# A change to a kernel

A Trainium2 kernel in raw Bass. Each change is traced through the code before it is run; then its result is given, and at the end why.

## The inputs

From the reference program:

~~~python
D_MODEL = 1024
BATCH = 1
SEQ = 256
DEPTH = 1
HEAD_DIM = 64
N_MOBA_HEADS = 6
N_DIFF_HEADS = 6
N_SB_HEADS = 6
DIFF_QK_DIM = HEAD_DIM // 2
MOBA_BLOCK = 256
MOBA_TOPK = 3
MOBA_Q_CHUNK = 64
Q_BLOCK = 128
D_FF = 2816
N_BRANCH = 3
LN_EPS = 1e-5
SUBLN_EPS = 1e-5
MOBA_W = N_MOBA_HEADS * HEAD_DIM
DIFF_QK_W = N_DIFF_HEADS * 2 * DIFF_QK_DIM
DIFF_V_W = N_DIFF_HEADS * HEAD_DIM
SB_W = N_SB_HEADS * HEAD_DIM
IN_SIZES = (MOBA_W, MOBA_W, MOBA_W, DIFF_QK_W, DIFF_QK_W, DIFF_V_W, SB_W, SB_W, SB_W, N_BRANCH * D_MODEL)
N_IN = 3 * MOBA_W + 2 * DIFF_QK_W + DIFF_V_W + 3 * SB_W + N_BRANCH * D_MODEL
F32 = jnp.float32
DEPTH_2 = 2
N_A_LAYERS = DEPTH_2 // 2
N_B_LAYERS = DEPTH_2 - N_A_LAYERS
CONV_WIDTH = 3
N_HEADS = 16
HEAD_DIM_2 = D_MODEL // N_HEADS
N_KV_GROUPS = 4
HEADS_PER_GROUP = N_HEADS // N_KV_GROUPS
CMP_BLOCK = 32
CMP_STRIDE = 16
CMP_HIDDEN = 4 * HEAD_DIM_2
SEL_BLOCK = 64
N_SELECT = 16
WINDOW = 512
N_KV_SLOTS = 6
QUERY_CHUNK = 32
EPS = 1e-6
def setup_inputs(seed=0):
    out = dict(first_inputs(seed))
    for name, value in second_inputs(seed + 1).items():
        if name != "x":
            out[name + "_2"] = value
    return out
def setup_inputs(seed=0):
    import zlib
    import numpy as np
    out = dict(_drawn_inputs(seed))
    spreads = {}
    factors = {'b_gate': 8.0,
     'diff_lambda': 3.325,
     'diff_subln_g': 8.0,
     'ffn_norm_2': 3.505,
     'kv_norm_2': 8.0,
     'cmp_pos_2': 2.876,
     'cmp_b1_2': 41.066,
     'k_norm_2': 8.0,
     'q_norm_2': 8.0}
    for name, (base, spread) in spreads.items():
        noise = np.random.default_rng([zlib.crc32(name.encode()), seed]).standard_normal(out[name].shape)
        drawn = base * np.exp(spread * noise) if base else spread * noise
        out[name] = __import__('jax').numpy.asarray(drawn.astype(out[name].dtype))
    for name, factor in factors.items():
        out[name] = (out[name] * factor).astype(out[name].dtype)
    return out
~~~

## The kernel

This version passes the check below. Parts that the changes do not touch are left out, as marked.

~~~python
from contextlib import ExitStack
import concourse.bass as bass
from concourse import mybir
F32 = mybir.dt.float32
F32R = mybir.dt.float32r
BF16 = mybir.dt.bfloat16
ALU = mybir.AluOpType
ACT = mybir.ActivationFunctionType
AX = mybir.AxisListType
P = 128
D = 1024
KC = D // P
S = 256
NT = S // P
# ... lines 15 to 21 left out
HD = 64
# ... lines 23 to 30 left out
DIFF_SCALE = 32.0 ** -0.5
MASKED = -1e30
N_CMP = 15
GROUPS = 4
PER_GROUP = 4
# ... lines 36 to 38 left out
CONV_W, POS, CMP_B, Q_NORM, K_NORM, SUBLN, ROWS = 0, 24, 56, 60, 61, 64, 65
# ... lines 40 to 45 left out
def two_block_kernel(nc, t, out):
# ... lines 47 to 50 left out
    with ExitStack() as ctx:
        def sb(name, shape, dt=F32):
            return ctx.enter_context(nc.sbuf_tensor(name, shape, dt))
        def sem(name):
            return ctx.enter_context(nc.semaphore(name))
# ... lines 56 to 62 left out
        z_sb = sb("z_sb", [P, NT, D])
        xT = sb("xT", [P, KC, 2, S], F32R)
        xT_hi, xT_lo = xT[:, :, 0, :], xT[:, :, 1, :]
# ... lines 66 to 75 left out
        ident = sb("ident", [P, P])
        ident_b = sb("ident_b", [P, P], BF16)
        cols = sb("cols", [P, 80])
        bank = [ctx.enter_context(nc.psum_tensor(f"bank{i}", [P, 512], F32)) for i in range(8)]
        Y = [[bank[2], bank[3]], [bank[6], bank[7]]]
# ... lines 81 to 100 left out
        k_cmp = sb("k_cmp", [P, 2, 2 * 16])
        key_n = sb("key_n", [P, 2, NT, S])
        kc_n = sb("kc_n", [GROUPS * 16, 2 * HD])
        v_cmp = sb("v_cmp", [P, GROUPS, PER_GROUP * HD])
        xc_hi, xc_lo, hid_row, cmp_w2, hid, hid_v, key_sq, key_ms, cmp_bias, kc_sq, kc_ms = layer_memory([
            ("xc_hi", [P, 2, XC], F32R), ("xc_lo", [P, 2, XC], F32R),
            ("hid_row", [CMP_ROWS, 2, CMP_HID], F32),
            ("cmp_w2", [P, 2, 2, HD], F32), ("hid", [P, 2, 2, GROUPS * 16], F32),
            ("hid_v", [P, 2, GROUPS, PER_GROUP, 32], F32),
            ("key_sq", [P, 2, NT, S], F32), ("key_ms", [P, 2, 2, NT * GROUPS], F32),
            ("cmp_bias", [P, 2, 2], F32), ("kc_sq", [GROUPS * 16, HD], F32),
            ("kc_ms", [GROUPS * 16, 4], F32)])
        NQ = D // HD
        wg, wg_hi, wg_lo, branch_gate, q_ms, qT, sel_p, sel_pT, cmp_p, cmp_pT, cmp_mask, cmp_valid, cmp_row, sel_max, sel_sum, \
            sel_coef, sel_add = layer_memory([
                ("wg", [P, KC, 3 * NQ], F32), ("wg_hi", [P, KC, 3 * NQ], F32R), ("wg_lo", [P, KC, 3 * NQ], F32R),
                ("branch_gate", [P, NT, 3 * NQ], F32), ("q_ms", [P, 2, 2, NQ], F32),
                ("qT", [P, 2, PER_GROUP, S], F32),
                ("sel_p", [P, 2, 3, 512], F32), ("sel_pT", [P, 2, 3, 512], F32),
                ("cmp_p", [P, NT, NQ, 32], F32), ("cmp_pT", [P, NT, GROUPS, P], F32),
                ("cmp_mask", [P, NT, 16], F32), ("cmp_valid", [P, NT, 16], F32), ("cmp_row", [P, 2, NT, NQ], F32),
# ... lines 122 to 127 stand in the diff
            ("hT_hi", [P, FC, S], F32R), ("hT_lo", [P, FC, S], F32R),
            ("silu", [P, NT, 256], F32), ("h", [P, NT, 256], F32)])
        conv_v, conv_a, conv_c, conv_y, _, yT_hi, yT_lo, conv_b = layer_memory([
            ("conv_v", [P, KC, S + 2], F32), ("conv_a", [P, KC, S], F32), ("conv_c", [P, 2, 512], F32),
            ("conv_y", [P, 2, 512], F32), ("y_pad", [P, 16], F32), ("yT_hi", [P, KC, S], F32R), ("yT_lo", [P, KC, S], F32R),
# ... lines 133 to 194 left out
        keyT_psum = sem("keyT_psum")
        keys_ready = sem("keys_ready")
        values_ready = sem("values_ready")
        loaded_wg = sem("loaded_wg")
        wg_high = sem("wg_high")
# ... lines 200 to 206 stand in the diff
        q_rstd = sem("q_rstd")
        q_normed = sem("q_normed")
        qT_psum = sem("qT_psum")
        qT_ready = sem("qT_ready")
        cmp_masks = sem("cmp_masks")
        cmp_scored = sem("cmp_scored")
        cmp_shifted = sem("cmp_shifted")
        cmp_exped = sem("cmp_exped")
        cmp_weighted = sem("cmp_weighted")
# ... lines 216 to 222 stand in the diff
        sel_weighed = sem("sel_weighed")
        selT_psum = sem("selT_psum")
        selT_act = sem("selT_act")
        selT_dve = sem("selT_dve")
        sel_out = sem("sel_out")
        attended = sem("attended")
# ... lines 229 to 282 left out
        def normed_at(n, tt, which=None):
# ... lines 284 to 288 left out
        MOBA, DIFF, STICK = range(3)
# ... lines 290 to 322 left out
        UNITS = 2 * GROUPS
        Q_IN = [[0, 1], [6, 7]]
        Q_T = [[1, 2], [6, 7]]
        SCORES = [[3, 4, 5], [0, 1, 2]]
        CMP_OUT = [6, 7]
# ... lines 328 to 345 left out
        def _(sp):
# ... lines 347 to 377 left out
            for n, kind in enumerate(phases):
                s0 = first_slab[n]
                if kind == FFN:
# ... lines 381 to 391 left out
                    if n == 0:
                        for at, src in ((CONV_W, t["conv_w_2"][0].rearrange("w (k p) -> (w k) p", p=P)),
                                        (POS, t["cmp_pos_2"].rearrange("a (c q) d -> (a c) (q d)", q=2)),
                                        (CMP_B, t["cmp_b1_2"].rearrange("a (b p) -> (a b) p", p=P))):
                            sp.dma_start(z_sb[at:at + src.shape[0], 0, 0:P], src).then_inc(loaded_rows, 16)
                        for at, src in ((Q_NORM, t["q_norm_2"]), (K_NORM, t["k_norm_2"]), (SUBLN, t["diff_subln_g"])):
                            for twice in range(2):
                                sp.dma_start(z_sb[at:at + src.shape[0], 0, twice * HD:(twice + 1) * HD], src).then_inc(loaded_rows, 16)
                        sp.dma_start(z_sb[:, 1, 0:P], t["diff_lambda"][0].rearrange("a d -> (a d)").partition_broadcast(P)).then_inc(loaded_lam, 16)
# ... lines 401 to 480 left out
            def step(ins):
                made[0] += 1
                ins.then_inc(pool_step, 1)
                pool.wait_ge(pool_step, made[0])
# ... lines 485 to 538 left out
        def _(act):
# ... lines 540 to 574 left out
            for n, kind in enumerate(phases):
                s0 = first_slab[n]
                if kind == MIXER:
                    def tile_out(tile):
                        what = TILES[tile]
                        if what[0] in QKV:
                            _, blocks, first = QKV[what[0]]
                            act.wait_ge(slab_used, s0 + MIX_SLABS.index((tile, 1)) + 1)
                            for i in range(blocks // 2):
# ... lines 584 to 588 left out
                                nc.scalar.activation(qk[:, at:first + 2 * i + 2, :], src, ACT.Copy,
                                                     scale=HD ** -0.5 if queries else 1.0).then_inc(pair_read[tile % 2], 1)
# ... lines 591 to 601 left out
                    def logs_of(u):
# ... lines 603 to 607 left out
                        nc.scalar.activation(p, p, ACT.Exp, scale=-1.0).then_inc(logs, 1)
                        act.wait_ge(logs, k + 2)
                        nc.scalar.activation(p, p, ACT.Ln, bias=1.0).then_inc(logs, 1)
                    def weights_of(u):
                        b = u // HEADS
                        if b == STICK:
                            p = prob[:, u % 2, :]
                            act.wait_ge(score_read, u + 1)
                            nc.scalar.activation(p, p, ACT.Exp).then_inc(prob_ready, 1)
                            return
                        scale = HD ** -0.5 if b == MOBA else DIFF_SCALE
# ... lines 619 to 627 left out
                    def transposed(u):
# ... lines 629 to 631 left out
                        nc.scalar.activation(probT[:, u % 2, :], bank[6][:, 0:BW], ACT.Copy).then_inc(probT_ready, 1)
                    def pair_out(p, src):
# ... lines 634 to 636 left out
                        nc.scalar.activation(oT_hi[:, p % BC, :], src, ACT.Copy).then_inc(oT_high, 1)
                    def pair_begins(p):
# ... lines 639 to 644 left out
                        nc.scalar.activation(o_f, bank[7][:, 0:S], ACT.Copy).then_inc(o_copied, 1)
                        act.wait_ge(o_copied, k + 1)
                        nc.scalar.activation(ms_d, o_f, ACT.Square).then_inc(o_square, 1)
                    def pair_roots(p):
# ... lines 649 to 652 left out
                        nc.scalar.activation(o_root, o_root, ACT.Exp, scale=-0.5).then_inc(o_rstd, 1)
# ... lines 654 to 687 left out
                if kind == CONV:
                    split_to(s0 + 4)
                    for half in range(2):
                        act.wait_ge(slab_used, s0 + 2 * half + 2)
# ... lines 692 to 695 left out
                    for j in range(4):
# ... lines 697 to 701 left out
                        nc.scalar.activation(conv_c[:, j % 2, :], bank[4 * (j % 2)][:], ACT.Copy).then_inc(conv_c_ready, 1)
                        split_to(k + 1 + LEAD)
                        act.wait_ge(conv_y_ready, j + 1)
                        nc.scalar.activation(yT_hi[:, 2 * j:2 * j + 2, :], conv_y[:, j % 2, :].rearrange("p (k m) -> p k m", k=2),
                                             ACT.Copy).then_inc(yT_high, 1)
                    boundary(n)
                if kind == KV:
                    split_to(s0 + 4)
                    act.wait_ge(xc_zero, 1)
                    nc.scalar.activation(tokens_of(xc_hi)[:, :, GROUPS, 0:32:2], cols[:, POS:POS + 32].rearrange("p (a c) -> p a c", a=2),
                                         ACT.Copy).then_inc(xc_high, 1)
# ... lines 713 to 715 left out
                    def keys_out(slot, used):
# ... lines 717 to 720 left out
                        for tt in range(NT):
                            nc.scalar.activation(v[:, tt, :], bank[2 * slot + tt][:, S:2 * S], ACT.Copy).then_inc(values_ready, 1)
# ... lines 723 to 725 left out
                    for kv in range(2):
                        for gp in range(2):
                            src = bank[4 + kv][HD * gp:HD * (gp + 1), :].rearrange("p (b m) -> p b m", b=2)
                            for on in range(2):
                                nc.scalar.activation(tokens_of(xc_hi)[HD * on:HD * (on + 1), kv, gp:GROUPS:2, 0:S - on], src[:, :, on:S],
                                                     ACT.Copy).then_inc(xc_high, 1)
# ... lines 732 to 735 left out
                    def hidden_out(kv):
                        act.wait_ge(slab_used, s0 + 8 + 2 * kv)
                        nc.scalar.activation(hid_row[:, kv, :], bank[6 + kv][0:CMP_ROWS, 0:CMP_HID], ACT.Copy).then_inc(hid_rows, 1)
# ... lines 739 to 752 left out
                    nc.scalar.activation(kc_sq[:], bank[6][0:GROUPS * 16, 0:HD], ACT.Square, accum_out=kc_ms[:, 0:1]).then_inc(kc_squared, 1)
                if kind == NSA:
                    act.wait_ge(loaded_wg, 16)
                    nc.scalar.activation(wg_hi[:], wg[:], ACT.Copy).then_inc(wg_high, 1)
                    def squares(j, tt):
# ... lines 758 to 761 left out
                        nc.scalar.activation(z_sb[:, tt, 512 * j:512 * (j + 1)], bank[Q_IN[j][tt]][:], ACT.Square).then_inc(q_squared, 1)
# ... lines 763 to 769 left out
                    def exponentials(w):
                        act.wait_ge(sel_neg, w + 1)
                        if w >= 2:
                            act.wait_ge(selT_psum, w - 1)
                            act.wait_ge(sel_weighed, w - 1)
                        for tt in range(NT):
                            for r in range(PER_GROUP):
                                b, at = score_place(tt, r)
                                ins = nc.scalar.activation(sel_p[:, w % 2, b, at], bank[SCORES[w % 2][b]][:, at], ACT.Exp,
                                                           bias=sel_max[:, w % 2, tt * PER_GROUP + r:tt * PER_GROUP + r + 1],
                                                           accum_out=sel_sum[:, w % 2, tt, r:r + 1])
                        ins.then_inc(sel_exped, 1)
                    def transposed_weights(w):
                        act.wait_ge(selT_psum, w + 1)
                        if w >= 2:
                            act.wait_ge(sel_out, w - 1)
                        for b in range(2):
# ... lines 787 to 798 stand in the diff
                    for tt in range(NT):
# ... lines 800 to 815 stand in the diff
                if kind == FFN:
                    f = ffn_number[n]
                    def hidden(j):
                        act.wait_ge(hT_psum, token_before[n] + j + 1)
                        nc.scalar.activation(hT_hi[:, 2 * j:2 * j + 2, :],
                                             hidden_bank(n, j)[:].rearrange("p (c m) -> p c m", c=2),
                                             ACT.Copy).then_inc(hT_high, 1)
                    def feature_tile(j):
# ... lines 824 to 827 left out
                        for fb in range(2):
                            nc.scalar.activation(silu[:, fb, :], FEATURES[j % 2][fb][:, S:2 * S], ACT.Copy).then_inc(low_half, 1)
                        act.wait_ge(hT_ready, before)
                        for fb in range(2):
                            nc.scalar.activation(h[:, fb, :], FEATURES[j % 2][2 + fb][:, S:2 * S], ACT.Copy).then_inc(low_half, 1)
# ... lines 833 to 836 left out
                        nc.scalar.activation(hT_hi[:, 2 * j:2 * j + 2, :], h[:], ACT.Copy).then_inc(hT_high, 1)
# ... lines 838 to 853 left out
                    if n == 0:
                        act.wait_ge(lam_dots, 1)
                        nc.scalar.activation(lam_col[:, 2:4], lam_col[:, 0:2], ACT.Exp).then_inc(lam_exp, 1)
# ... lines 857 to 863 left out
        def _(dve):
            steps = [0]
            def step(ins):
                steps[0] += 1
                ins.then_inc(dve_step, 1)
                dve.wait_ge(dve_step, steps[0])
# ... lines 870 to 903 left out
            def layer_norm(n, tt, factor):
# ... lines 905 to 909 left out
                nc.vector.tensor_scalar(stats[:, 4 * tt + 2:4 * tt + 3], stats[:, 4 * tt + 1:4 * tt + 2], LN_EPS / factor ** 2, None,
                                        ALU.add).then_inc(spread, 1)
            def layer_norm_apply(n, tt):
# ... lines 913 to 918 left out
                nc.vector.scalar_tensor_tensor(out=xt, in0=xt, scalar=rstd, in1=gain[:, 1, :],
                                               op0=ALU.mult, op1=ALU.add).then_inc(normed, 1)
            def rms_norm(n, tt):
                dve.wait_ge(squared, NT * rms_uses[n] + tt + 1)
                nc.vector.tensor_scalar(stats[:, 10 + 2 * tt:11 + 2 * tt], stats[:, 8 + tt:9 + tt], 1.0 / D, RMS_EPS,
                                        ALU.mult, ALU.add).then_inc(spread, 1)
# ... lines 925 to 945 left out
            def small_columns():
                dve.wait_ge(cols_psum, 1)
                nc.vector.tensor_copy(cols[:, 0:ROWS], bank[7][:, 0:ROWS]).then_inc(cols_ready, 1)
                dve.wait_ge(cols_ready, 1)
            def small_parameters():
# ... lines 951 to 954 left out
                nc.vector.tensor_reduce(lam_col[:, 0:2], dots, AX.X, ALU.add).then_inc(lam_dots, 1)
# ... lines 956 to 960 left out
            for n, kind in enumerate(phases):
                s0 = first_slab[n]
                if kind == MIXER:
                    def tile_out(tile):
# ... lines 965 to 976 left out
                        elif what[0] == "gate":
                            _, b, half = what
# ... lines 979 to 983 left out
                            for tt in range(NT):
                                nc.vector.tensor_tensor(gates[:, tt, at], src[tt][:], b_gate[:, b, at], ALU.add).then_inc(gate_sum, 1)
                            dve.wait_ge(gate_sum, 4 * b + 2 * half + 2)
                            nc.vector.engine_nop().then_inc(pair_read[tile % 2], 2)
                        elif what[0] == "branch":
                            _, b, half = what
                            at = slice(half * 512, (half + 1) * 512)
                            dve.wait_ge(slab_used, s0 + branch_slab(b, half) + 1)
                            for tt in range(NT):
                                dve.wait_ge(gated, 4 * b + 2 * half + tt + 1)
# ... lines 994 to 1002 left out
                    def maxima_of(u):
# ... lines 1004 to 1007 left out
                        scale = HD ** -0.5 if b == MOBA else DIFF_SCALE
# ... lines 1009 to 1052 left out
                    def pair_spread(p):
                        dve.wait_ge(o_sums, p - BC + 1)
                        nc.vector.tensor_scalar(ms_d, bank[7][:, S:2 * S], 1.0 / HD, SUBLN_EPS, ALU.mult, ALU.add).then_inc(o_spread, 1)
# ... lines 1056 to 1135 left out
                if kind == KV:
# ... lines 1137 to 1150 left out
                    nc.vector.tensor_tensor(tokens_of(xc_lo)[:, :, GROUPS, 0:32:2], cols[:, POS:POS + 32].rearrange("p (a c) -> p a c", a=2),
                                            tokens_of(xc_hi)[:, :, GROUPS, 0:32:2].bitcast(F32), ALU.subtract).then_inc(xc_ready, 1)
# ... lines 1153 to 1155 left out
                    def keys_spread(slot):
# ... lines 1157 to 1159 left out
                        nc.vector.tensor_scalar(ms, ms, 1.0 / HD, RMS_EPS, ALU.mult, ALU.add).then_inc(key_spread, 1)
                    def keys_norm(slot):
                        dve.wait_ge(key_rstd, slot + 1)
                        dve.wait_ge(values_ready, NT * (slot + 1))
                        for tt in range(NT):
                            each = key_ms[:, slot, 1, tt * GROUPS:(tt + 1) * GROUPS].unsqueeze(2).to_broadcast([P, GROUPS, HD])
# ... lines 1166 to 1172 left out
                    for kv in range(2):
                        dve.wait_ge(xc_high, 1 + 4 * (kv + 1))
                        for gp in range(2):
                            src = bank[4 + kv][HD * gp:HD * (gp + 1), :].rearrange("p (b m) -> p b m", b=2)
                            for on in range(2):
                                part = slice(HD * on, HD * (on + 1))
                                nc.vector.tensor_tensor(tokens_of(xc_lo)[part, kv, gp:GROUPS:2, 0:S - on], src[:, :, on:S],
                                                        tokens_of(xc_hi)[part, kv, gp:GROUPS:2, 0:S - on].bitcast(F32), ALU.subtract).then_inc(xc_ready, 1)
# ... lines 1181 to 1201 left out
                    nc.vector.tensor_scalar(kc_ms[:, 1:2], kc_ms[:, 0:1], 1.0 / HD, RMS_EPS, ALU.mult, ALU.add).then_inc(kc_spread, 1)
# ... lines 1203 to 1211 left out
                if kind == NSA:
                    dve.wait_ge(wg_high, 1)
                    nc.vector.tensor_tensor(wg_lo[:], wg[:], wg_hi[:].bitcast(F32), ALU.subtract).then_inc(wg_ready, 1)
                    def queries_spread(j, tt):
                        dve.wait_ge(q_squared, NT * j + tt + 1)
                        ms = q_ms[:, j, 0, 8 * tt:8 * (tt + 1)]
                        step(nc.vector.tensor_reduce(ms, z_sb[:, tt, 512 * j:512 * (j + 1)].rearrange("p (h d) -> p h d", h=8), AX.X, ALU.add))
                        nc.vector.tensor_scalar(ms, ms, 1.0 / HD, RMS_EPS, ALU.mult, ALU.add).then_inc(q_spread, 1)
                    def queries_norm(j, tt):
                        dve.wait_ge(q_rstd, NT * j + tt + 1)
                        for gp in range(2):
                            at = 256 * gp
                            each = q_ms[:, j, 1, 8 * tt + 4 * gp:8 * tt + 4 * gp + 4].unsqueeze(2).to_broadcast([P, PER_GROUP, HD])
                            ins = nc.vector.tensor_tensor(q_n[:, tt, j, :].rearrange("p (r g d) -> p r g d", r=PER_GROUP, g=2)[:, :, gp, :],
# ... lines 1226 to 1243 stand in the diff
                    def per_query(x):
                        return x[:].unsqueeze(2).to_broadcast([P, NT, NQ, 16])
                    def per_head(x):
                        return x.unsqueeze(3).to_broadcast([P, NT, NQ, 16])
                    def row_maxima(w):
                        dve.wait_ge(sel_scored, w + 1)
                        if w >= 2:
                            dve.wait_ge(sel_exped, w - 1)
                        for b in range(3):
                            heads = 4 if b == 0 else 2
                            to = sel_max[:, w % 2, 0:4] if b == 0 else sel_max[:, w % 2, 2 + 2 * b:4 + 2 * b]
                            ins = nc.vector.tensor_reduce(to, bank[SCORES[w % 2][b]][:].rearrange("p (r m) -> p r m", r=heads), AX.X, ALU.max)
                        step(ins)
                        nc.vector.tensor_scalar(sel_max[:, w % 2, :], sel_max[:, w % 2, :], -1.0, None, ALU.mult).then_inc(sel_neg, 1)
                    def transposed_weights(w):
                        dve.wait_ge(selT_psum, w + 1)
                        if w >= 2:
                            dve.wait_ge(sel_out, w - 1)
                        nc.vector.tensor_copy(sel_pT[:, w % 2, 2, :], bank[SCORES[w % 2][2]][:]).then_inc(selT_dve, 1)
                    def weigh(w):
                        g, branch = w // 2, 1 + w % 2
                        dve.wait_ge(sel_exped, w + 1)
                        dve.wait_ge(branch_gates, 1)
                        step(nc.vector.reciprocal(sel_sum[:, w % 2, :, :], sel_sum[:, w % 2, :, :]))
                        gate = branch_gate[:].rearrange("p t (h c) -> p t h c", c=3)[:, :, PER_GROUP * g:PER_GROUP * (g + 1), branch]
                        nc.vector.tensor_tensor(sel_coef[:, w % 2, :, :], sel_sum[:, w % 2, :, :], gate, ALU.mult).then_inc(sel_weighed, 1)
                    def add_unit(w):
                        g = w // 2
# ... lines 1272 to 1277 stand in the diff
                        nc.vector.tensor_tensor(zg, zg, sel_add[:].rearrange("p (t n) -> p t n", t=NT), ALU.add).then_inc(attended, 1)
# ... lines 1279 to 1305 stand in the diff
                    dve.wait_ge(branch_gates, 1)
                    gate = branch_gate[:].rearrange("p t (h c) -> p t h c", c=3)[:, :, :, 0]
# ... lines 1308 to 1322 stand in the diff
                            row_maxima(w + 2)
                    evacuate_input(inputs_before(n) + 1, HALVES_FIRST[0:2])
                    add_unit(UNITS - 1)
                    evacuate_input(inputs_before(n) + 1, HALVES_FIRST[2:4], 2)
                    boundary(n, 1.0, s0 + 8)
                if kind == FFN:
# ... lines 1329 to 1365 left out
                    def keys_out(slot, b):
                        dve.wait_ge(keyT_psum, slot + 1)
                        nc.vector.tensor_scalar((k_sel, k_win)[slot][:].rearrange("p b m -> p (b m)"), bank[b][:],
                                                cols[:, K_NORM + 1 + slot:K_NORM + 2 + slot], None, ALU.mult).then_inc(keys_ready, 1)
# ... lines 1370 to 1390 left out
        def _(pe):
            def product(o, x_hi, x_lo, wh, wl, first, last_one, shared=False):
                nc.tensor.matmul(o, x_lo, wh, start=first, stop=False, skip_group_check=shared)
                nc.tensor.matmul(o, x_hi, wl, start=False, stop=False, skip_group_check=shared)
                return nc.tensor.matmul(o, x_hi, wh, start=False, stop=last_one, skip_group_check=shared)
# ... lines 1396 to 1411 left out
            def project(n, s0, slabs, lhs_hi, lhs_lo, ready, second_free=None, behind_first=None):
                def part(d, tiles, known=False):
                    hi, lo = slab_view((s0 + d) % SLOTS, 2, D)
                    each = [(c, slice(tt * P, (tt + 1) * P), slice(half * 512, (half + 1) * 512), Y[tt][half][:])
# ... lines 1416 to 1475 left out
            def token_slab(k, kh, width, at, dst, shared=False, tiles=range(NT)):
                hi, lo = slab_view(k % SLOTS, 4, width)
                each = [(c, tt, slice(tt * P, (tt + 1) * P)) for c in range(4) for tt in tiles]
# ... lines 1479 to 1519 left out
            for n, kind in enumerate(phases):
# ... lines 1521 to 1614 left out
                if kind == MIXER:
                    def slab(d, tokens=range(NT)):
# ... lines 1617 to 1622 left out
                        elif what[0] == "branch":
# ... lines 1624 to 1626 left out
                            for c in range(BC):
                                for tt in range(NT):
                                    toks = slice(tt * P, (tt + 1) * P)
# ... lines 1630 to 1645 left out
                    def scores(u):
                        b, hd = u // HEADS, u % HEADS
                        if before(u) > 0:
                            pe.wait_ge(score_read, before(u))
                        for m in range(2 if b == DIFF else 1):
                            dst = bank[4 + (m if b == DIFF else u % 2)]
                            size = 32 if b == DIFF else HD
                            rows_at = slice(HD * (hd % 2) + 32 * m, HD * (hd % 2) + 32 * m + size)
                            q, key = qk[rows_at, 2 * BC * b + hd // 2, :], qk[rows_at, 2 * BC * b + BC + hd // 2, :]
                            if b == STICK:
                                for tt in range(NT):
                                    toks = slice(tt * P, (tt + 1) * P)
                                    o = dst[:, 2 * tt * P:(2 * tt + 1) * P]
                                    nc.tensor.matmul(o, q[:, toks], key[:, toks], start=True, stop=False)
                                    nc.tensor.matmul(o, ident_b[:], near[:], start=False, stop=True)
                                ins = nc.tensor.matmul(dst[:, P:2 * P], q[:, P:S], key[:, 0:P], start=True, stop=True)
                            else:
                                nc.tensor.matmul(dst[:, ROWS_A], q[:, 0:P], key[:, 0:P], start=True, stop=True)
                                ins = nc.tensor.matmul(dst[:, ROWS_B], q[:, P:S], key, start=True, stop=True)
                        ins.then_inc(scored, 1)
                    def transpose_weights(u):
                        side = 0 if u // HEADS == DIFF else u % 2
                        pe.wait_ge(prob_ready, u + 1)
                        if u > 0:
                            pe.wait_ge(probT_ready, u)
                        for i in range(3):
                            ins = nc.tensor.transpose(bank[6][:, i * P:(i + 1) * P], prob[:, side, i * P:(i + 1) * P], ident[:])
                        ins.then_inc(probT_psum, 1)
                    def outputs(u):
                        b, hd = u // HEADS, u % HEADS
                        pe.wait_ge(probT_ready, u + 1)
                        if hd == 0:
                            for name in (["v of moba, sb"], ["v of diff"], ["k, v of sb"])[b]:
                                projected(name)
                        if u % 2 == 0 and u > 0:
                            p = u // 2 - 1
                            if p // BC == DIFF:
                                pe.wait_ge(o_spread, p - BC + 1)
                            else:
                                pe.wait_ge(oT_ready, p + 1)
                        dst = bank[7][HD * (hd % 2):HD * (hd % 2 + 1), :]
                        v = [v_mix[:, tt, b * BW + hd * HD:b * BW + (hd + 1) * HD] for tt in range(NT)]
                        p = probT[:, u % 2, :]
                        nc.tensor.matmul(dst[:, 0:P], v[0], p[:, 0:P], start=True, stop=True)
                        nc.tensor.matmul(dst[:, P:S], v[0], p[:, P:2 * P], start=True, stop=False)
                        nc.tensor.matmul(dst[:, P:S], v[1], p[:, 2 * P:3 * P], start=False, stop=True).then_inc(o_psum, 1)
# ... lines 1692 to 1730 left out
                    project(n, s0 + 32, KC // 2, xT_hi, xT_lo, lambda d: pe.wait_ge(xT_ready, first_input + (2 if d < 2 else 4)),
                            behind_first=second_half)
                if kind == CONV:
# ... lines 1734 to 1752 left out
                    project(n, s0 + 12, KC // 2, yT_hi, yT_lo, lambda d: pe.wait_ge(yT_ready, d + 1),
# ... lines 1754 to 1789 left out
                if kind == NSA:
                    def transpose_queries(j):
                        pe.wait_ge(q_normed, NT * (j + 1))
                        for rp in range(2):
                            for r in range(2):
                                for tt in range(NT):
                                    at = slice((2 * rp + r) * P, (2 * rp + r + 1) * P)
                                    o = bank[Q_T[j][rp]][:, r * S + tt * P:r * S + (tt + 1) * P]
                                    ins = nc.tensor.transpose(o, q_n[:, tt, j, at], ident[:])
                            ins.then_inc(qT_psum, 1)
# ... lines 1800 to 1810 stand in the diff
                        if tt == NT - 1:
                            ins.then_inc(slab_used, 1)
                        elif kh == 1:
                            ins.then_inc(queries_psum, 1)
# ... lines 1815 to 1826 left out
                    def scores(w):
                        g, keys = w // 2, (k_sel, k_win)[w % 2]
                        key = keys[HD * (g % 2):HD * (g % 2 + 1), g // 2, :]
                        if w >= 2:
                            pe.wait_ge(selT_act, w - 1)
                            pe.wait_ge(selT_dve, w - 1)
                        banks = [bank[i] for i in SCORES[w % 2]]
                        for b in range(3):
                            heads = 4 if b == 0 else 2
                            o = banks[b][:].rearrange("p (r m) -> p r m", r=heads)[:, :, (S - P) * (b > 0):]
                            nc.tensor.matmul(o, ident_b[:], causal[:].unsqueeze(1).to_broadcast([P, heads, P]), start=True, stop=False,
                                             skip_group_check=True)
                        for tt in range(NT):
                            for r in range(PER_GROUP):
                                b, at = score_place(tt, r)
                                ins = nc.tensor.matmul(banks[b][:, at], query(g, r, tt), key[:, 0:P * (tt + 1)], start=False, stop=True,
                                                       skip_group_check=True)
                        ins.then_inc(sel_scored, 1)
                    def transpose_weights(w):
                        pe.wait_ge(sel_exped, w + 1)
                        for b in range(3):
                            for i in range(4):
                                at = slice(i * P, (i + 1) * P)
                                ins = nc.tensor.transpose(bank[SCORES[w % 2][b]][:, at], sel_p[:, w % 2, b, at], ident[:])
                        ins.then_inc(selT_psum, 1)
                    def outputs(w):
                        g, values = w // 2, (v_sel, v_win)[w % 2]
                        pe.wait_ge(selT_act, w + 1)
                        pe.wait_ge(selT_dve, w + 1)
                        if w >= 2:
                            pe.wait_ge(attended, w - 1)
                        for tt in range(NT):
                            for r in range(PER_GROUP):
                                b, at = score_place(tt, r)
                                o = bank[6 + w % 2][:, (tt * PER_GROUP + r) * HD:(tt * PER_GROUP + r + 1) * HD]
                                for key_tile in range(tt + 1):
                                    p = sel_pT[:, w % 2, b, at.start + key_tile * P:at.start + (key_tile + 1) * P]
                                    ins = nc.tensor.matmul(o, p, values[:, key_tile, g * HD:(g + 1) * HD], start=key_tile == 0, stop=key_tile == tt)
# ... lines 1865 to 1903 stand in the diff
                            scores(w + 2)
                    first_input = 4 * (inputs_before(n) + 1)
                    pe.wait_ge(attended, UNITS // 2)
                    transpose_input(z_sb, HALVES_FIRST[0:2])
                    outputs(UNITS - 1)
                    project(n, s0 + 4, KC // 2, xT_hi, xT_lo, lambda d: pe.wait_ge(xT_ready, first_input + (2 if d < 2 else 4)),
                            second_free=lambda: pe.wait_ge(attended, UNITS),
                            behind_first=lambda: transpose_input(z_sb, HALVES_FIRST[2:4]))
# ... lines 1912 to 1930 left out
~~~

## The check

Each version is built for the chip and then run in the instruction-level simulator with its race detector on. The run must end, and the outputs must be finite and agree with the reference within bounds. A version can fail by a data race, a semaphore race, a deadlock, NaN or inf, wrong values, a read of memory that it has not written, or a refusal by the build. The simulator fills memory that was never written with NaN and refuses most reads of bytes that still belong to an earlier tile.

## Change 1, to the kernel above

~~~diff
--- before.py
+++ after.py
@@ -122,6 +122,7 @@
                 ("sel_max", [P, 2, 8], F32), ("sel_sum", [P, 2, NT, PER_GROUP], F32), ("sel_coef", [P, 2, NT, PER_GROUP], F32),
                 ("sel_add", [P, 512], F32)])
         q_n = sel_pT[:].rearrange("p a b c -> p (a b c)")[:, 0:NT * D].rearrange("p (t n c) -> p t n c", t=NT, n=2)
+        gate_rows = sel_add[0:3 * NQ, 0:S]
         cmp_l = sel_add[:].rearrange("p (t h n) -> p t h n", t=NT, h=NQ)
         _, hT_hi, hT_lo, silu, h = layer_memory([
             ("h_pad", [P, 32], F32),
@@ -200,7 +201,12 @@
         wg_ready = sem("wg_ready")
         gates_psum = sem("gates_psum")
         queries_psum = sem("queries_psum")
+        gate_rows_out = sem("gate_rows_out")
+        gatesT_psum = sem("gatesT_psum")
+        gates_out = sem("gates_out")
         gates_exped = sem("gates_exped")
+        cmp_masked = sem("cmp_masked")
+        cmp_added = sem("cmp_added")
         branch_gates = sem("branch_gates")
         q_squared = sem("q_squared")
         q_spread = sem("q_spread")
@@ -216,7 +222,6 @@
         cmpT_psum = sem("cmpT_psum")
         cmpT_ready = sem("cmpT_ready")
         cmp_out = sem("cmp_out")
-        z_started = sem("z_started")
         sel_scored = sem("sel_scored")
         sel_neg = sem("sel_neg")
         sel_exped = sem("sel_exped")
@@ -787,12 +792,12 @@
                             ins = nc.scalar.activation(sel_pT[:, w % 2, b, :], bank[SCORES[w % 2][b]][:], ACT.Copy)
                         ins.then_inc(selT_act, 1)
                     exponentials(0)
-                    act.wait_ge(gates_psum, 1)
-                    nc.scalar.activation(branch_gate[:].rearrange("p t n -> p (t n)"), bank[2][:, 0:NT * 3 * NQ], ACT.Exp,
-                                         scale=-1.0).then_inc(gates_exped, 1)
+                    act.wait_ge(gates_out, 1)
+                    nc.scalar.activation(branch_gate[:], branch_gate[:], ACT.Exp, scale=-1.0).then_inc(gates_exped, 1)
                     transposed_weights(0)
+                    exponentials(1)
                     split_to(s0 + 7)
-                    exponentials(1)
+                    exponentials(2)
                     act.wait_ge(cmp_shifted, 1)
                     nc.scalar.activation(cmp_l, cmp_l, ACT.Exp).then_inc(cmp_exped, 1)
                     transposed_weights(1)
@@ -800,16 +805,9 @@
                         act.wait_ge(cmpT_psum, tt + 1)
                         nc.scalar.activation(cmp_pT[:, tt, :, :].rearrange("p g m -> p (g m)"), bank[CMP_OUT[tt]][:], ACT.Copy)\
                             .then_inc(cmpT_ready, 1)
-                    for tt in range(NT):
-                        act.wait_ge(cmp_out, tt + 1)
-                        for half in range(2):
-                            nc.scalar.activation(z_sb[:, tt, 512 * half:512 * (half + 1)], bank[CMP_OUT[half]][:], ACT.Copy)\
-                                .then_inc(z_started, 1)
-                        if tt == 0:
-                            exponentials(2)
-                    for w in range(2, UNITS):
-                        if w > 2:
-                            exponentials(w)
+                    transposed_weights(2)
+                    for w in range(3, UNITS):
+                        exponentials(w)
                         transposed_weights(w)
                     evacuate_input(inputs_before(n) + 1, HALVES_FIRST)
                     boundary(n)
@@ -1226,18 +1224,18 @@
                                                           bank[Q_IN[j][tt]][:, at:at + 256].rearrange("p (r d) -> p r d", r=PER_GROUP),
                                                           each, ALU.mult)
                         ins.then_inc(q_normed, 1)
-                    def queries_out(j):
-                        for rp in range(2):
-                            dve.wait_ge(qT_psum, 2 * j + rp + 1)
-                            nc.vector.tensor_scalar(qT[:, j, 2 * rp:2 * rp + 2, :].rearrange("p r m -> p (r m)"), bank[Q_T[j][rp]][:],
-                                                    cols[:, Q_NORM:Q_NORM + 1], HD ** -0.5, ALU.mult, ALU.mult).then_inc(qT_ready, 1)
+                    def queries_out(j, rp):
+                        dve.wait_ge(qT_psum, 2 * j + rp + 1)
+                        nc.vector.tensor_scalar(qT[:, j, 2 * rp:2 * rp + 2, :].rearrange("p r m -> p (r m)"), bank[Q_T[j][rp]][:],
+                                                cols[:, Q_NORM:Q_NORM + 1], HD ** -0.5, ALU.mult, ALU.mult).then_inc(qT_ready, 1)
                     queries_spread(0, 0)
                     queries_norm(0, 0)
                     queries_spread(0, 1)
                     queries_norm(0, 1)
                     queries_spread(1, 0)
                     split_to(s0 + 4)
-                    queries_out(0)
+                    queries_out(0, 0)
+                    queries_out(0, 1)
                     queries_norm(1, 0)
                     queries_spread(1, 1)
                     split_to(s0 + 5)
@@ -1272,6 +1270,14 @@
                         dve.wait_ge(sel_weighed, w + 1)
                         dve.wait_ge(sel_out, w + 1)
                         each = sel_coef[:, w % 2, :, :].rearrange("p t r -> p (t r)").unsqueeze(2).to_broadcast([P, NT * PER_GROUP, HD])
+                        if w == 0:
+                            for tt in range(NT):
+                                at = slice(tt * PER_GROUP, (tt + 1) * PER_GROUP)
+                                ins = nc.vector.tensor_tensor(z_sb[:, tt, 0:S].rearrange("p (r d) -> p r d", d=HD),
+                                                              bank[6][:].rearrange("p (r d) -> p r d", d=HD)[:, at, :], each[:, at, :], ALU.mult)
+                            ins.then_inc(attended, 1)
+                            dve.wait_ge(attended, 1)
+                            return
                         step(nc.vector.tensor_tensor(sel_add[:].rearrange("p (r d) -> p r d", d=HD),
                                                      bank[6 + w % 2][:].rearrange("p (r d) -> p r d", d=HD), each, ALU.mult))
                         zg = z_sb[:, :, 256 * g:256 * (g + 1)]
@@ -1279,27 +1285,40 @@
                         dve.wait_ge(attended, w + 1)
                     row_maxima(0)
                     queries_norm(1, 1)
+                    dve.wait_ge(gates_psum, 1)
+                    nc.vector.tensor_copy(gate_rows, bank[2][0:3 * NQ, 0:S]).then_inc(gate_rows_out, 1)
+                    queries_out(1, 0)
+                    dve.wait_ge(gatesT_psum, 1)
+                    gate_of = branch_gate[:].rearrange("p t n -> p (t n)")
+                    nc.vector.tensor_copy(gate_of, bank[2][:, S:S + NT * 3 * NQ]).then_inc(gates_out, 1)
+                    queries_out(1, 1)
                     split_to(s0 + 6)
-                    queries_out(1)
-                    gate_of = branch_gate[:].rearrange("p t n -> p (t n)")
                     dve.wait_ge(gates_exped, 1)
                     step(nc.vector.tensor_scalar(gate_of, gate_of, 1.0, None, ALU.add))
                     nc.vector.reciprocal(gate_of, gate_of).then_inc(branch_gates, 1)
+                    row_maxima(1)
                     transposed_weights(0)
                     weigh(0)
-                    row_maxima(1)
+                    top, total = cmp_row[:, 0, :, :], cmp_row[:, 1, :, :]
+                    def masked(j):
+                        dve.wait_ge(cmp_scored, j + 1)
+                        for gp in range(2):
+                            for tt in range(NT):
+                                o = cmp_l[:, tt, :, :].rearrange("p (j g r) n -> p j g r n", j=2, g=2)[:, j, gp, :, :]
+                                src = bank[6][:, tt * S:(tt + 1) * S].rearrange("p (j r g n) -> p j r g n", j=2, r=PER_GROUP, g=2)[:, j, :, gp, :]
+                                mask = cmp_mask[:, tt, :].unsqueeze(1).to_broadcast([P, PER_GROUP, 16])
+                                ins = nc.vector.tensor_tensor(o, src, mask, ALU.add)
+                        ins.then_inc(cmp_masked, 1)
                     dve.wait_ge(cmp_masks, 1)
-                    dve.wait_ge(cmp_scored, 1)
-                    top, total = cmp_row[:, 0, :, :], cmp_row[:, 1, :, :]
-                    for gp in range(2):
-                        for tt in range(NT):
-                            o = cmp_l[:, tt, :, :].rearrange("p (j g r) n -> p j g r n", j=2, g=2)[:, :, gp, :, :]
-                            src = bank[6][:, tt * S:(tt + 1) * S].rearrange("p (j r g n) -> p j r g n", j=2, r=PER_GROUP, g=2)[:, :, :, gp, :]
-                            mask = cmp_mask[:, tt, :].unsqueeze(1).unsqueeze(1).to_broadcast([P, 2, PER_GROUP, 16])
-                            ins = nc.vector.tensor_tensor(o, src, mask, ALU.add)
-                    step(ins)
+                    masked(0)
+                    row_maxima(2)
+                    masked(1)
+                    dve.wait_ge(cmp_masked, 2)
                     step(nc.vector.tensor_reduce(top, cmp_l, AX.X, ALU.max))
                     nc.vector.tensor_tensor(cmp_l, cmp_l, per_head(top), ALU.subtract).then_inc(cmp_shifted, 1)
+                    transposed_weights(1)
+                    weigh(1)
+                    add_unit(0)
                     dve.wait_ge(cmp_exped, 1)
                     step(nc.vector.tensor_reduce(total, cmp_l, AX.X, ALU.add))
                     step(nc.vector.reciprocal(total, total))
@@ -1308,15 +1327,23 @@
                     step(nc.vector.tensor_tensor(total, total, gate, ALU.mult))
                     step(nc.vector.tensor_tensor(cmp_l, cmp_l, per_query(cmp_valid), ALU.mult))
                     nc.vector.tensor_tensor(cmp_p[:, :, :, 0:16], cmp_l, per_head(total), ALU.mult).then_inc(cmp_weighted, 1)
-                    transposed_weights(1)
-                    weigh(1)
-                    row_maxima(2)
+                    row_maxima(3)
+                    transposed_weights(2)
+                    weigh(2)
+                    def add_compressed(tt):
+                        dve.wait_ge(cmp_out, tt + 1)
+                        nc.vector.tensor_tensor(z_sb[:, tt, 0:S], bank[CMP_OUT[0]][:, 0:S], z_sb[:, tt, 0:S], ALU.add)
+                        nc.vector.tensor_copy(z_sb[:, tt, S:2 * S], bank[CMP_OUT[0]][:, S:2 * S])
+                        nc.vector.tensor_copy(z_sb[:, tt, 2 * S:4 * S], bank[CMP_OUT[1]][:]).then_inc(cmp_added, 1)
+                    add_compressed(0)
+                    add_compressed(1)
+                    dve.wait_ge(cmp_added, NT)
+                    row_maxima(4)
                     split_to(s0 + 7)
-                    row_maxima(3)
-                    dve.wait_ge(z_started, 2 * NT)
-                    add_unit(0)
-                    for w in range(2, UNITS):
+                    for w in range(3, UNITS):
                         transposed_weights(w)
+                        if w == 3:
+                            add_unit(1)
                         weigh(w)
                         add_unit(w - 1)
                         if w + 2 < UNITS:
@@ -1800,11 +1827,14 @@
                     def branch_gate_sums():
                         pe.wait_ge(wg_ready, 1)
                         for c in range(KC):
-                            for tt in range(NT):
-                                toks = slice(tt * P, (tt + 1) * P)
-                                ins = product(bank[2][:, tt * 3 * NQ:(tt + 1) * 3 * NQ], xT_hi[:, c, toks], xT_lo[:, c, toks], wg_hi[:, c, :],
-                                              wg_lo[:, c, :], c == 0 and tt == 0, c == KC - 1, shared=True)
+                            ins = product(bank[2][0:3 * NQ, 0:S], wg_hi[:, c, :], wg_lo[:, c, :], xT_hi[:, c, :], xT_lo[:, c, :], c == 0, c == KC - 1)
                         ins.then_inc(gates_psum, 1)
+                    def transpose_gates_back():
+                        pe.wait_ge(gate_rows_out, 1)
+                        for tt in range(NT):
+                            ins = nc.tensor.transpose(bank[2][:, S + tt * 3 * NQ:S + (tt + 1) * 3 * NQ], gate_rows[:, tt * P:(tt + 1) * P],
+                                                      ident[0:3 * NQ, 0:3 * NQ])
+                        ins.then_inc(gatesT_psum, 1)
                     def queries_at(j, kh, tt):
                         pe.wait_ge(xT_ready, 4 * inputs_before(n) + 2 * tt + kh + 1)
                         ins = token_slab(s0 + 2 * j + kh, kh, 512, slice(0, 512), lambda tt: bank[Q_IN[j][tt]][:], tiles=[tt])
@@ -1865,39 +1895,52 @@
                         ins.then_inc(sel_out, 1)
                     pe.wait_ge(qT_ready, 2)
                     pe.wait_ge(consts, 2)
+                    def compressed_scores(j):
+                        pe.wait_ge(qT_ready, 2 * j + 2)
+                        for tt in range(NT):
+                            for r in range(PER_GROUP):
+                                at = tt * S + (j * PER_GROUP + r) * 32
+                                ins = nc.tensor.matmul(bank[6][:, at:at + 32], qT[:, j, r, tt * P:(tt + 1) * P], k_cmp[:, j, :], start=True, stop=True)
+                        ins.then_inc(cmp_scored, 1)
+                    def compressed_out(tt):
+                        for g in range(GROUPS):
+                            o = bank[CMP_OUT[g // 2]][:, (g % 2) * S:(g % 2 + 1) * S]
+                            ins = nc.tensor.matmul(o, cmp_pT[:, tt, g, :], v_cmp[:, g, :], start=True, stop=True)
+                        ins.then_inc(cmp_out, 1)
                     scores(0)
                     branch_gate_sums()
                     transpose_queries(1)
+                    transpose_gates_back()
+                    pe.wait_ge(gates_out, 1)
+                    scores(1)
                     transpose_weights(0)
-                    pe.wait_ge(gates_exped, 1)
-                    scores(1)
                     pe.wait_ge(qT_ready, 4)
-                    for tt in range(NT):
-                        for j in range(2):
-                            for r in range(PER_GROUP):
-                                at = tt * S + (j * PER_GROUP + r) * 32
-                                ins = nc.tensor.matmul(bank[6][:, at:at + 32], qT[:, j, r, tt * P:(tt + 1) * P], k_cmp[:, j, :], start=True, stop=True)
-                    ins.then_inc(cmp_scored, 1)
+                    compressed_scores(0)
                     scores(2)
+                    compressed_scores(1)
                     transpose_weights(1)
+                    pe.wait_ge(cmp_masked, 2)
+                    outputs(0)
+                    scores(3)
                     pe.wait_ge(cmp_weighted, 1)
+                    pe.wait_ge(attended, 1)
                     for tt in range(NT):
                         for g in range(GROUPS):
                             p = cmp_p[:, tt, PER_GROUP * g:PER_GROUP * (g + 1), :].rearrange("p r n -> p (r n)")
                             ins = nc.tensor.transpose(bank[CMP_OUT[tt]][:, g * P:(g + 1) * P], p, ident[:])
                         ins.then_inc(cmpT_psum, 1)
+                    transpose_weights(2)
                     pe.wait_ge(cmpT_ready, NT)
-                    for tt in range(NT):
-                        if tt > 0:
-                            scores(3)
-                            pe.wait_ge(z_started, 2 * tt)
-                        for g in range(GROUPS):
-                            o = bank[CMP_OUT[g // 2]][:, (g % 2) * S:(g % 2 + 1) * S]
-                            ins = nc.tensor.matmul(o, cmp_pT[:, tt, g, :], v_cmp[:, g, :], start=True, stop=True)
-                        ins.then_inc(cmp_out, 1)
-                    pe.wait_ge(z_started, 2 * NT)
-                    outputs(0)
-                    for w in range(2, UNITS):
+                    compressed_out(0)
+                    scores(4)
+                    pe.wait_ge(cmp_added, 1)
+                    compressed_out(1)
+                    transpose_weights(3)
+                    pe.wait_ge(cmp_added, NT)
+                    outputs(1)
+                    outputs(2)
+                    scores(5)
+                    for w in range(4, UNITS):
                         transpose_weights(w)
                         outputs(w - 1)
                         if w + 2 < UNITS:
~~~

### Trace

1. Hunks in order.
- New view `gate_rows = sel_add[0:48, 0:256]`, aliasing `cmp_l`.
- New semaphores `gate_rows_out`, `gatesT_psum`, `gates_out`, `cmp_masked`, `cmp_added`; `z_started` removed.
- ACT: gate Exp in place on `branch_gate` after `gates_out`; order is exponentials(0), gate Exp, transposed_weights(0), exponentials(1), split_to, exponentials(2), cmp Exp, transposed_weights(1).
- ACT: the `z_sb` copies from banks 6, 7 go; then transposed_weights(2), loop from 3.
- DVE: `queries_out(j, rp)` split per bank.
- DVE: `add_unit(0)` writes `z_sb[:, tt, 0:256]` directly from bank 6.
- DVE: gate copies from bank 2, `masked(j)` from bank 6 into `cmp_l`, reordering.
- DVE: `add_compressed(tt)` from banks 6, 7 into `z_sb`.
- PE: gate sums into `bank[2][0:48, 0:256]`, transposed back to columns 256:352.
- PE: `compressed_scores(j)`, `compressed_out(tt)`, new order.

2. Gate path, bank 2. Is bank 2 shared unordered? Q_T[0] = [1, 2] is read by queries_out(0, ·); PE passes `pe.wait_ge(qT_ready, 2)` before any gate matmul. The first matmul has start=True (c == 0), output 48 × 256 fp32. DVE copies after `gates_psum`; the transposes wait `gate_rows_out`; input [48, 128] gives [128, 48] at columns 256 and 304, in (t n) order. scores(1) writes banks 0, 1, 2 after `pe.wait_ge(gates_out, 1)`. The ACT Exp works in SBUF after the same semaphore. Closed by those four waits.

3. `gate_rows` against `cmp_l`. PE reads `gate_rows`, increments `gatesT_psum`; DVE waits it before `masked(0)` writes `sel_add`. Later `add_unit(1)` rewrites `sel_add` on DVE after `cmp_exped` and after `cmp_out`, which follows `cmp_weighted`. Ordered.

4. `q_n` aliases `sel_pT`. ACT transposed_weights(0) waits `selT_psum` 1, incremented after transpose_queries(1) on PE. The Trainium skill, "PSUM — Partial Sum Buffer", states that matmuls start and complete in program order, so the reads of `q_n` are finished.

5. Bank 6 at the compressed scores. New PE order:
`pe.wait_ge(qT_ready, 4)`, compressed_scores(0), scores(2), compressed_scores(1).
For j = 0: at = tt·256 + r·32, columns 0:128 and 256:384; `cmp_scored` becomes 1. For j = 1: columns 128:256 and 384:512 of the same bank 6, all 128 partitions; `cmp_scored` becomes 2.
DVE masked(0) waits `cmp_scored` ≥ 1 and reads `bank[6]` in four `tensor_tensor` ops, columns within 0:128 and 256:384. masked(1) waits 2.
Question: does anything order the matmuls of compressed_scores(1) against the reads of masked(0)?
Waits PE passes between the two: scores(2) has `selT_act` ≥ 1 and `selT_dve` ≥ 1; compressed_scores(1) has `qT_ready` ≥ 4. `selT_dve` 1 comes from DVE transposed_weights(0), which stands before weigh(0) and masked(0) in DVE order. `selT_act` 1 comes from ACT transposed_weights(0), which depends on nothing from masked(0). `qT_ready` 4 is earlier still. The first wait on `cmp_masked` is `pe.wait_ge(cmp_masked, 2)`, after compressed_scores(1) and transpose_weights(1). So PE writes are not held behind the DVE reads.
The other direction: masked(0) waits only `cmp_scored` 1, `cmp_masks` 1, and, through weigh(0), `sel_exped` 1 and `branch_gates` 1; row_maxima(1) waits `sel_scored` 2. None comes from compressed_scores(1). So the DVE reads are not held behind the PE writes either.
The bytes are disjoint, but the Trainium skill, "PSUM — Partial Sum Buffer", states that two engines on the same bank and quadrant collide even at disjoint columns, and that guarding must be by bank and quadrant. Before the change, all 16 matmuls finished before the single `cmp_scored` increment that DVE waited for. Now a PE write and a DVE read of bank 6, partitions 0 to 127, have no order: a PSUM bank conflict. The timing makes overlap plausible as well: both sides are released by DVE transposed_weights(0), PE after 11 score matmuls, DVE after weigh(0).

6. Banks 3, 4, 5 and `sel_*` slot 0. scores(2) follows both transposed_weights(0). row_maxima(2) waits `sel_scored` 3 and `sel_exped` 1. exponentials(2) waits `sel_neg` 3, `selT_psum` 1, `sel_weighed` 1; weigh(0) precedes. transposed_weights(2) on both engines waits `sel_out` 1. `sel_coef` slot 0: add_unit(0) reads it and ends on `dve.wait_ge(attended, 1)` before weigh(2). Nothing open here.

7. Deadlock? ACT: exponentials(2) needs row_maxima(2), which needs scores(2), which needs ACT transposed_weights(0), done earlier. cmp Exp needs `cmp_shifted`, needing `cmp_scored` 2, available. DVE transposed_weights(1) needs PE transpose_weights(1), needing `sel_exped` 2. add_unit(0) needs outputs(0): `cmp_masked` 2, met. scores(3) needs `selT_act` 2: ACT transposed_weights(1) after cmp Exp, met. `cmp_weighted` follows add_unit(0) and `cmp_exped`. row_maxima(3) needs `sel_scored` 4. transpose_weights(2), compressed_out(0), add_compressed(0); scores(4) needs `selT_act` 3 (ACT after the cmpT copies) and `selT_dve` 3, both reachable. compressed_out(1), then transpose_weights(3) needs exponentials(3): `sel_neg` 4, `selT_psum` 2, `sel_weighed` 2, met. DVE transposed_weights(3) waits `sel_out` 2: outputs(1) follows `cmp_added` 2. outputs(2) waits `attended` 1. Loop w = 4: outputs(3) waits `attended` 2 from add_unit(1). Last trip w = 7: outputs(6) waits 5. The bodies of `split_to` are left out; its moved calls are not judged. No cycle in the printed lines.

8. Banks 6, 7 later. outputs(0) follows `cmp_masked` 2; the cmp transposes wait `attended` 1; compressed_out(0) waits `cmpT_ready` 2; compressed_out(1) waits `cmp_added` 1; outputs(1), (2) wait `cmp_added` 2. `cmp_added` rides on the third op of add_compressed, which reads bank 7 while the first two read bank 6; the DVE queue is strict FIFO, and whether the detector counts the earlier reads as covered is not settled by the printed lines. This point lies after step 5.

9. `z_sb` values. Columns 0:256: add_unit(0) writes, add_compressed adds bank 6 columns 0:256 (g = 0), one PSUM input only. Columns 256:512 from g = 1, 512:1024 from bank 7 (g = 2, 3). add_unit(1) to (7) add afterwards, behind `dve.wait_ge(cmp_added, NT)`. The earlier Square contents of `z_sb` were read by queries_spread under `step`. The `masked` index split (j g r) against (j r g n) matches at = (j·4 + r)·32. Sums are complete; `attended` still reaches 8.

10. Weighing. Values, shapes and counts hold, and no deadlock appears. The one unordered pair is step 5: PE compressed_scores(1) writing bank 6 while DVE masked(0) reads bank 6, with no semaphore in either direction on any schedule. It is met before anything in steps 8 and 9. The remaining doubt is whether the detector reports a bank conflict only on real overlap in time. The forecast is a data race as a PSUM bank conflict on bank 6.

Verdict before the run: it fails with a data race (chance of passing: 20 in 100).

### Result

The version failed with a data race.

~~~text
PsumBankConflict: PSUM bank conflict (core 0): PE WRITE(bank6) and the earlier DVE READ(bank6) both use PSUM bank 6, partitions 0-31, and nothing orders them: the earlier instruction is DVE instruction #1009 and engine PE is only synchronized with DVE instructions through #1005.
Prior Instruction I-4808 : DVE TensorTensor out=[dt.float32@sel_add_set+256:[[512, 128], [1, 64]]] in=[dt.float32@bank6_set+256:[[512, 128], [32, 4], [1, 16]], dt.float32@cmp_mask_set+16:[[32, 128], [0, 4], [1, 16]]] op=AluOpType.add 
Current Instruction I-13286 :  PE Matmult wait:S[qT_ready]>=4 out=[dt.float32@bank6_set+128:[[512, 128], [1, 32]]] in=[dt.float32@k_cmp_set+32:[[64, 128], [1, 32]], dt.float32@qT_set+1024:[[2048, 128], [1, 128]]] start_tensor_calc=True stop_tensor_calc=True tile_size=(128, 128) tile_position=(0, 0) 
~~~

## Trying a fix

Step 5 found it: Prior Instruction I-4808, DVE #1009, is masked(0) reading bank6+256; Current Instruction I-13286 is compressed_scores(1) writing bank6+128. PE is synchronized only through #1005. PE must wait for the first cmp_masked increment before writing the second half.

~~~diff
--- before.py
+++ after.py
@@ -1918,4 +1918,5 @@
                     compressed_scores(0)
                     scores(2)
+                    pe.wait_ge(cmp_masked, 1)
                     compressed_scores(1)
                     transpose_weights(1)
~~~

The count of 1 rides on the last read of masked(0), so PE writes bank 6 only behind it. That read needs compressed_scores(0), scores(1) and transpose_weights(0), all issued earlier on PE, so no cycle appears. The second increment needs cmp_scored 2 and follows the new wait. The remaining risk is a later fault among the reordered units, in the left-out split_to bodies or in the values. Chance of passing: 82 in 100.

The patched version passed the check.

The run confirms that the added wait orders the pair and that the version ends with right values; it was not run on a chip. The patch cures the fault. It gives up the overlap of `compressed_scores(1)` with `masked(0)`; sending j = 1 to bank 7, read side included, is another place. "PE writes bank 6 only behind it" holds for `compressed_scores(1)`; `compressed_scores(0)` writes it before that read.

## Why change 1 failed

The rule comes from the Trainium skill, "PSUM — Partial Sum Buffer": two engines on one bank and quadrant collide even at disjoint columns. Before the change, all 16 matmuls preceded the single `cmp_scored` increment that DVE waited for.

A chip would be harmed whenever the two overlap: that page reports `PSUM_COLLISION` and wrong read data (not run).

The trace in hindsight. Step 5 decided it, naming the pair and the missing order in both directions.

Step 2 is false in "Closed by those four waits": the DVE copy of bank 2, columns 256:352, needs a fifth wait, `dve.wait_ge(gatesT_psum, 1)`, which the code has. Step 5 is loosely worded in "PE after 11 score matmuls". The 11 matmuls of `scores(2)` (3 mask, 8 score) are right, but only 8 are score matmuls. Its list after "masked(0) waits only" is also incomplete. Earlier DVE lines wait for more, such as `gatesT_psum` 1 and the `selT_psum` 1 of `transposed_weights(0)`. None of these comes from `compressed_scores(1)`, so the conclusion holds.

Step 10's doubt is answered by the message's wording: it says "nothing orders them" and gives the missing synchronization, not an overlap in time, as its ground.

Step 8's open point, `cmp_added` on the third op only, stands unchanged in the patched version, so the checker accepts it. On the chip it was not run.

Step 7 rested on the left-out `split_to` bodies and said so. The patched version keeps that order, adds one wait on PE, and ends.

To carry over. When matmuls into one PSUM bank are split into parts with separate increments so that a reader can start early, check that each later part uses another bank or other quadrants, or is ordered before or after that read. Disjoint columns of the same bank and quadrant do not protect.
